# A change to a kernel

A Trainium2 kernel in Tile. Each change is traced through the code before it is run; then its result is given, and at the end why.

## The inputs

From the reference program:

~~~python
D_MODEL = 1024
BATCH = 1
SEQ = 512
DEPTH = 2
GRID_W = 64
CTX_LEN = 256
Q_BLOCK = 128
ROPE_THETA = 10000.0
EPS = 1e-6
N_MOD = 6
N_BRANCH = 3
CONV_DIM = 512
CONV_WIDTH = 31
MLA_HEADS = 8
MLA_Q_RANK = 384
MLA_KV_RANK = 256
MLA_NOPE = 64
MLA_ROPE = 32
MLA_V = 64
MLA_QK = MLA_NOPE + MLA_ROPE
GQA_HEADS = 8
GQA_KV_HEADS = 2
GQA_HEAD_DIM = 64
GQA_GROUP = GQA_HEADS // GQA_KV_HEADS
D_FF = 2816
FFN_CONV_WIDTH = 3
MLA_SCALE = MLA_QK ** -0.5
GQA_SCALE = GQA_HEAD_DIM ** -0.5
SECTION_WIDTHS = (2 * CONV_DIM, MLA_Q_RANK, MLA_KV_RANK, MLA_ROPE,
                  GQA_HEADS * GQA_HEAD_DIM, GQA_KV_HEADS * GQA_HEAD_DIM, GQA_KV_HEADS * GQA_HEAD_DIM,
                  N_BRANCH * D_MODEL)
IN_COLS = 2 * CONV_DIM + MLA_Q_RANK + MLA_KV_RANK + MLA_ROPE + (GQA_HEADS + 2 * GQA_KV_HEADS) * GQA_HEAD_DIM + N_BRANCH * D_MODEL
kernel_name = 'hybrid_conv_mla_gqa_dit_trunk'
~~~

The reference program's inputs, by name, type and shape:

~~~text
x: float32 [1, 512, 1024]
c: float32 [1, 1024]
ctx: float32 [1, 256, 1024]
c_ctx: float32 [1024]
w_mod: float32 [2, 1024, 6144]
b_mod: float32 [2, 6144]
g_norm1: float32 [2, 1024]
g_norm2: float32 [2, 1024]
w_in: float32 [2, 1024, 5536]
b_gate: float32 [2, 3072]
conv_dw_w: float32 [2, 31, 512]
conv_dw_b: float32 [2, 512]
conv_ln_g: float32 [2, 512]
conv_ln_b: float32 [2, 512]
w_conv_out: float32 [2, 512, 1024]
g_q_a: float32 [2, 384]
w_q_b: float32 [2, 384, 768]
g_kv_a: float32 [2, 256]
w_kv_b: float32 [2, 256, 1024]
g_mla_q: float32 [2, 96]
g_mla_k: float32 [2, 96]
w_mla_o: float32 [2, 512, 1024]
g_gqa_q: float32 [2, 64]
g_gqa_k: float32 [2, 64]
w_gqa_o: float32 [2, 512, 1024]
w_out: float32 [2, 1024, 1024]
w_up: float32 [2, 1024, 5632]
ffn_dw_w: float32 [2, 3, 5632]
ffn_dw_b: float32 [2, 5632]
w_down: float32 [2, 2816, 1024]
~~~

## The kernel

This version passes the check below. Parts that the changes do not touch are left out, as marked.

~~~python
from collections import deque
from contextlib import ExitStack
import concourse.bass as bass
import concourse.tile as tile
from concourse import mybir
from concourse._compat import with_exitstack
F32 = mybir.dt.float32
F32R = mybir.dt.float32r
I32 = mybir.dt.int32
AF = mybir.ActivationFunctionType
ALU = mybir.AluOpType
# ... lines 12 to 17 stand in the diff
QK, NOPE, ROPE = 96, 64, 32
DFF = 2816
KF = DFF // 128
GROUPS = [6, 6, 5, 5]
EPS = 1e-6
MLA_SCALE = QK ** -0.5
GQA_SCALE = NOPE ** -0.5
RAW_BUFS, SPLIT_BUFS, BIG_BUFS, HALF_BUFS = 4, 4, 42, 11
LAG = 4
PUMP = (1, 2, 4, 5)
POOL_LO = (2, 5)
DVE_HI, DVE_LO = (0,), (3,)
V_BMOD, V_GN1, V_GN2, V_BG = 0, 48, 56, 64
V_CW, V_CB, V_LG, V_LB = 88, 212, 216, 220
V_GQA, V_GKVA, V_FW, V_FB, V_N = 224, 227, 229, 361, 405
G_MQ, G_MK, G_GQ, G_GK = 0, 96, 192, 256
XS, CS = (0, NX, 0), (NX, NCTX, 1)
XA, XB = (0, NX // 2, 0), (NX // 2, NX // 2, 0)
class Step:
    def __init__(self, blocks, fn, budget):
        self.blocks, self.fn, self.budget = blocks, fn, budget
class Feeder:
    def __init__(self, blocks, load, split):
        self.blocks, self.load, self.split = blocks, load, split
# ... lines 42 to 78 left out
def trunk_kernel(ctx: ExitStack, tc: tile.TileContext, x_t, ctx_t, cc, vec, grow, ident, rope,
# ... lines 80 to 82 left out
    def nm(s):
        uid[0] += 1
        return f"{s}_{uid[0]}"
    const = ctx.enter_context(tc.tile_pool(name="const", bufs=1))
    rawp = ctx.enter_context(tc.tile_pool(name="rawp", bufs=RAW_BUFS))
    hip = ctx.enter_context(tc.tile_pool(name="hip", bufs=SPLIT_BUFS))
    lop = ctx.enter_context(tc.tile_pool(name="lop", bufs=SPLIT_BUFS))
    bigp = ctx.enter_context(tc.tile_pool(name="bigp", bufs=BIG_BUFS))
    pp = ctx.enter_context(tc.tile_pool(name="pp", bufs=HALF_BUFS))
    smp = ctx.enter_context(tc.tile_pool(name="smp", bufs=12))
    psp = ctx.enter_context(tc.tile_pool(name="psp", bufs=8, space=bass.MemoryType.PSUM))
# ... lines 94 to 100 stand in the diff
        return smp.tile([128, 48], F32, tag="sm", name=nm(s))
    def psum(s):
        return psp.tile([128, 512], F32, tag="ps", name=nm(s))
    def dram(s, shape, dt=F32):
        return drp.tile(shape, dt, name=nm(s))
    mm = nc.tensor.matmul
    dma = nc.sync.dma_start
    act = nc.scalar.activation
    V, P = nc.vector, nc.gpsimd
    def cpA(o, i, scale=1.0):
        act(out=o, in_=i, func=AF.Copy, scale=scale)
    def cpV(o, i):
        V.tensor_copy(out=o, in_=i)
    def tt(e, o, a, b, op):
        e.tensor_tensor(out=o, in0=a, in1=b, op=op)
    def stt(o, a, s, b, op0, op1):
        V.scalar_tensor_tensor(out=o, in0=a, scalar=s, in1=b, op0=op0, op1=op1)
    def f(ap):
        return ap.bitcast(F32)
    def warm(func):
# ... lines 121 to 133 stand in the diff
    x_d = [dram("xd", [128, T]) for _ in range(KD)]
    cv_d = [[[dram("cvd", [128, T]) for _ in range(2)] for _ in range(4)] for _ in range(L)]
    og_d = [[[dram("ogd", [128, T]) for _ in range(2)] for _ in range(4)] for _ in range(L)]
# ... lines 137 to 143 stand in the diff
    def WP(ap, n):
        return (ap, n, True, True)
    def R(ap, n):
        return (ap, n, False)
    def wload(blk):
        ap, n = blk[:2]
        r = rawp.tile([128, 1024], F32, tag="raw", name=nm("raw"))
        dma(r[:, 0:n], ap)
        return r
    def wsplit(blk, r):
        n = blk[1]
        hi = hip.tile([128, 1024], F32R, tag="hi", name=nm("hi"))
        lo = lop.tile([128, 1024], F32R, tag="lo", name=nm("lo"))
        cpA(hi[:, 0:n], r[:, 0:n])
# ... lines 158 to 175 stand in the diff
            (wh, wl), (ah, al) = wts[k], acts[k]
            for j, (w, a) in enumerate(((wh, ah), (wh, al), (wl, ah))):
                for p, (c0, cn, _) in pss:
                    mm(p[:, 0:cn], lhsT=w, rhs=a[:, c0:c0 + cn],
                       start=(k == 0 and j == 0), stop=(k == n - 1 and j == 2))
    def ktiles(b, k0, n, m=128):
        hi, lo = b
# ... lines 183 to 200 left out
        for _, p in rsqrt_parts(z, n):
# ... lines 202 to 212 left out
    def bcast(o, r, t0, nt, cp=None):
# ... lines 214 to 223 left out
        def add(self, srcs):
            fresh = [s for s in srcs if s[1] not in self.seen]
            rest = [s for s in srcs if s[1] in self.seen]
            for s, c0, n in fresh:
                act(out=self.acc[:, c0:c0 + n], in_=s, func=AF.Square)
                self.seen.add(c0)
            if rest:
                sq = big("sq")
                for s, c0, n in rest:
                    act(out=sq[:, c0:c0 + n], in_=s, func=AF.Square)
                    tt(V, self.acc[:, c0:c0 + n], self.acc[:, c0:c0 + n], sq[:, c0:c0 + n], ALU.add)
    class Norm:
# ... lines 236 to 240 left out
        def sums(self, ci):
            c0, n, _ = self.chunks[ci]
            self.r[ci] = rstd(colsum(self.ss.acc, c0 // 128, n // 128), n // 128, D)
        def spread(self, ci):
            c0, n, _ = self.chunks[ci]
# ... lines 246 to 248 left out
        def apply(self, ci, ks=range(KD), flush=None):
            l = self.l
            c0, n, s = self.chunks[ci]
# ... lines 252 to 303 left out
    def mod_tail(l, r, m):
# ... lines 305 to 311 left out
        if r in (0, 2):
# ... lines 313 to 315 left out
            stt(am[l][i][:], mods[l][:, o:o + 8, :], 1.0,
                vm[l][:, g:g + 8].unsqueeze(2).to_broadcast([128, 8, 2]), ALU.add, ALU.mult)
    def mod_step(l, r, kt):
        def fn(b):
            if kt == 0:
# ... lines 321 to 327 stand in the diff
                cpA(m[:], p[:])
                bgq.append(None)
                bgq.append((0.5, lambda: mod_tail(l, r, m)))
        add([R(w_mod[(l * 3 + r - 1) * 16 + kt * 2 + h], 1024) for h in range(2)], fn)
    m0 = {}
    def mod_load(j):
        m0[j] = [big("m0") for _ in range(3)]
        for i, t in enumerate(m0[j]):
            n = min(T, 2 * D - i * T)
            dma(t[:, 0:n], w_m0[j, :, i * T:i * T + n])
    def mod_mm(j):
# ... lines 339 to 345 stand in the diff
        return m
    def mod_fin(j, m):
        q, t = psum("modT"), small("modr")
        for c in range(2):
            nc.tensor.transpose(q[:, c * 128:(c + 1) * 128], m[:, c * 128:(c + 1) * 128], idn[:])
        tv, md = t[:, 0:4].rearrange("p (c s) -> p c s", c=2), mods[0][:, j:j + 9:8, :]
        V.tensor_reduce(out=tv, in_=q[:, 0:256].rearrange("p (c g x) -> p c x g", c=2, g=4)[:, :, 0:2, :],
                        axis=AX.X, op=ALU.add)
        tt(V, md, tv, vm[0][:, V_BMOD + j:V_BMOD + j + 9:8].unsqueeze(2).to_broadcast([128, 2, 2]), ALU.add)
        stt(am[0][0][:, j, :], mods[0][:, KD + j, :], 1.0,
# ... lines 356 to 358 left out
        for _ in range(n):
            if bg:
                mod_step(*bg.pop(0))
    st = {}
    def setup():
# ... lines 364 to 369 left out
        dma(cct[:], cc)
        mod_load(0)
        dma(idn[:], ident)
        dma(vm[0][:], vec[0, :, 0:V_BG])
        V.memset(ones[:], 1.0)
        dma(ones_d.rearrange("o (p w) -> (o p) w", w=128), ones[0:T // 128, :])
        V.memset(cs[:], 0.0)
        for m in mxs:
            P.memset(m[:], 0.0)
        st["n1"] = Norm(0, 0, st["X"], [XS, CS])
        n1 = st["n1"] = Norm(0, 0, st["X"], [XS, CS])
        for k in range(KD):
# ... lines 382 to 388 stand in the diff
        st["spread"] = lambda: bcast(n1.rb, n1.r[0], 0, T // 128, cpV)
    def layer(l):
        last = l == L - 1
        qseg = [XS] if last else [XS, CS]
        aseg = [XS, CS]
        n2seg = [XA, XB] if last else [XS, CS]
# ... lines 395 to 412 stand in the diff
            sg = big("sg")
            for p, s in pg:
                act(out=sg[:, s[0]:s[0] + s[1]], in_=p[:, 0:s[1]], func=AF.Sigmoid)
# ... lines 416 to 442 stand in the diff
            tiles = [[(psum("gl"), s) for s in qseg] for _ in range(4)]
            def done(i):
                (glu_a if i % 2 else glu_g)(i // 2, tiles[i])
# ... lines 446 to 449 left out
        def glu_first(b):
            n1, ws = st["n1"], [ktiles(x, 0, KD) for x in b]
            tiles = [[(psum("gl"), s) for s in qseg] for _ in range(4)]
            feeder.kept = list(range(feeder.n_take - 4, feeder.n_take))
# ... lines 454 to 460 stand in the diff
                def fn(_):
                    if j + 3 < KD:
                        mod_load(j + 3)
                    else:
                        feeder.limit = 1 << 30
                    m = mod_mm(j)
                    gemm(tiles[0], ws[0], n1.H, [j - 1])
                    mod_fin(j, m)
                    for ci in range(2):
                        n1.apply(ci, [j], ci == 1)
                    rest(j - 1)
# ... lines 472 to 498 left out
        for j in range(2, 4):
# ... lines 500 to 508 left out
            add([W(w_a[l, 2 * j + 1], 1024)], afn, bud)
        def latent(k, key, segs, gcol, blk):
            def fn(b):
                pz = [(psum("z"), s) for s in segs]
                gemm(pz, ktiles(b[0], 0, KD), st["H"])
                hi, lo = big("zh", F32R), big("zl", F32R)
                g = vcol(gcol + k)
                if k == 0:
                    st[key + "ss"] = SumSq()
                    st[key] = []
                for p, s in pz:
                    c = slice(s[0], s[0] + s[1])
                    act(out=hi[:, c], in_=p[:, 0:s[1]], func=AF.Copy, scale=g)
# ... lines 522 to 528 stand in the diff
        for i in range(2):
            latent(i, "kva", aseg, V_GKVA, 11 + i)
        def tok(wsrc, nb, kper, ncols, nt, evac, pre=None, tb=None):
            acc = {}
            for bi in range(nb):
                def fn(b, bi=bi):
                    H = st["H"]
                    hi, lo = b[0]
                    if bi == 0:
                        acc["p"] = [psum("tk") for _ in range(nt)]
                    if bi == 1 and pre:
                        pre()
                    kk = [k for k in range(bi * kper, min(KD, (bi + 1) * kper))]
                    for t in range(nt):
                        p, tc_ = acc["p"][t], slice(t * 128, (t + 1) * 128)
                        for i, k in enumerate(kk):
                            w = slice(i * ncols, (i + 1) * ncols)
                            hh, hl = H[k][0][:, tc_], H[k][1][:, tc_]
                            for q, (a, ww) in enumerate(((hh, hi[:, w]), (hh, lo[:, w]), (hl, hi[:, w]))):
                                mm(p[:, 0:ncols], lhsT=a, rhs=ww, start=(k == 0 and q == 0),
                                   stop=(k == KD - 1 and q == 2))
                        if bi == nb - 1:
                            evac(t, p)
                n = min(kper, KD - bi * kper) * ncols
                add([W(wsrc(bi, n), n)], fn, tb[bi] if tb else bud)
        def lat_rstd():
            st["rqa"] = rstd(colsum(st.pop("qass").acc, 0, nq), nq, 384)
            st["rkva"] = rstd(colsum(st.pop("kvass").acc, 0, 6), 6, 256)
        def kkv_evac(t, p):
            if t == 0:
                st["gt"] = [big("gt") for _ in range(6)]
            c = cpV if t == 5 else cpA
            c(kr[:, t, :], p[:, 0:32])
            c(st["gt"][t][:, 512:768], p[:, 32:288])
# ... lines 563 to 572 stand in the diff
            v5 = v.rearrange("p t (a b e) -> p t a b e", a=2, b=2)
            s5 = rp[:, :, ROPE:2 * ROPE].rearrange("p t (a b e) -> p t a b e", a=2, b=2)
            for a in range(2):
                for bb in range(2):
                    tt(P, tv[:, :, a, bb, :], v5[:, :, a, 1 - bb, :], s5[:, :, a, bb, :], ALU.mult)
            tt(P, v, v, rp[:, :, 0:ROPE], ALU.mult)
            tt(P, v, v, tmp[:, 0:4 * ROPE].rearrange("p (t e) -> p t e", t=4), ALU.add)
        def rope_tok(e, v, nh, dim, t, off):
            q4 = dim // 4
            rp = st["rp"][:, t * 192:(t + 1) * 192]
            c = rp[:, off:off + dim]
            s = rp[:, off + dim:off + 2 * dim]
            tmp = half("rt")
# ... lines 586 to 594 left out
        def head_ss(view, nh, hd, dst):
            sq = half("hs") if nh * hd <= 512 else big("hs")
            sv = sq[:, 0:nh * hd].rearrange("p (h e) -> p h e", h=nh)
            act(out=sv, in_=view, func=AF.Square)
            V.tensor_reduce(out=dst, in_=sv, axis=AX.X, op=ALU.add)
        def qproj(b):
            qa = st["qa"]
            Q = [big("qm") for _ in range(nq)]
            for t in range(nq):
                p = [psum("qp") for _ in range(2)]
                for k in range(3):
                    hh, hl = qa[k][0][:, t * 128:(t + 1) * 128], qa[k][1][:, t * 128:(t + 1) * 128]
                    hi, lo = b[k]
                    for q, (a, w) in enumerate(((hh, hi), (hh, lo), (hl, hi))):
                        for i in range(2):
                            mm(p[i][:, 0:384], lhsT=a, rhs=w[:, i * 384:(i + 1) * 384],
                               start=(k == 0 and q == 0), stop=(k == 2 and q == 2))
                for i in range(2):
                    (cpA if i else cpV)(Q[t][:, i * 384:(i + 1) * 384], p[i][:, 0:384])
# ... lines 614 to 620 stand in the diff
            def a(t):
# ... lines 622 to 628 stand in the diff
                cpV(r3[:, 0:n].rearrange("p (t h) -> p t h", h=8),
                    st["rqa"][:, 0:nq].unsqueeze(2).to_broadcast([128, nq, 8]))
                v = small("qv")
                tt(V, v[:, :n], ss[0][:, :n], r3[:, :n], ALU.mult)
                tt(V, v[:, :n], v[:, :n], r3[:, :n], ALU.mult)
                V.tensor_scalar(v[:, :n], v[:, :n], 1.0 / QK, EPS, op0=ALU.mult, op1=ALU.add)
                y[0] = rsqrt(v, n)
# ... lines 636 to 642 stand in the diff
                    if t < 4:
                        rope_tok(V, qv[:, :, NOPE:QK], 8, ROPE, t, 0)
                return fn
            bgq.extend((0.9, a(t)) for t in range(nq))
            bgq.append((3.4, b))
            bgq.extend((2.8, c(t)) for t in range(nq))
            g_post()
        def g_post():
            for (c0, nh, g0, ts_) in ((512, 2, G_GK, 6), (0, 8, G_GQ, nq)):
                n = ts_ * nh
                ss, y = [None], [None]
                def view(t, c0=c0, nh=nh):
                    return st["gt"][t][:, c0:c0 + nh * 64].rearrange("p (h e) -> p h e", h=nh)
                def a(t, nh=nh, ss=ss, view=view):
                    def fn():
                        if t == 0:
                            ss[0] = small("gss")
                        head_ss(view(t), nh, 64, ss[0][:, t * nh:(t + 1) * nh])
# ... lines 661 to 665 left out
                def c(t, nh=nh, g0=g0, y=y, view=view):
                    def fn():
                        qv = view(t)
                        for h in range(nh):
                            stt(qv[:, h, :], qv[:, h, :], y[0][:, t * nh + h:t * nh + h + 1], gg[:, g0:g0 + 64],
                                ALU.mult, ALU.mult)
                        if t < 4:
                            rope_tok(V, qv, nh, 64, t, 64)
# ... lines 674 to 677 left out
            def gv_split():
                vg = []
                for i in range(3):
                    a = big("vg", F32R)
                    for e in range(2):
# ... lines 683 to 686 left out
                        cpA(v3[:, :, 0:64], s3)
                        cpA(v3[:, :, 64:65], ones[:, 0:2].unsqueeze(2))
                        tt(V, a[:, o + 130:o + 258].rearrange("p (h e) -> p h e", e=64), s3, f(v3[:, :, 0:64]),
                           ALU.subtract)
# ... lines 691 to 693 left out
        def ln_start(_):
            acc = [st.pop(("cv", j)) for j in range(4)]
# ... lines 696 to 716 stand in the diff
            def e():
                z["rb"] = big("lrb")
                bcast(z["rb"], z["r"], 0, nq)
# ... lines 720 to 732 stand in the diff
                def fn():
                    for i, t in enumerate(z.pop(("o", j))):
                        dma(cv_d[l][j][i][:, :nT], f(t[:, :nT]))
                return fn
            bgq.append((2.6, a))
            bgq.extend((None, None))
            bgq.append((0.1, b))
            bgq.extend((2.1, c(j)) for j in range(4))
            bgq.extend((None, None))
            bgq.append((2.6, d))
            bgq.extend((None, None))
            bgq.append((0.1, e))
# ... lines 745 to 748 left out
            bgq.extend([None, (0, spill(2)), None, (0, spill(3))])
        def gate_spill():
            for d, o in st.get("gs", []):
                dma(d, o)
            st["gs"] = []
        def gate(i):
            br, m = i % 3, i // 3
            def fn(b):
                gate_spill()
                pz = [(psum("gt"), s) for s in qseg]
                gemm(pz, ktiles(b[0], 0, KD), st["H"])
                for p, s in pz:
# ... lines 761 to 767 stand in the diff
        for i in range(24):
            gate(i)
            if i < 22:
                bg_step()
        def attn_pre(_):
            st.pop("H"), st.pop("ln")
            gate_spill()
        add([], attn_pre)
        def kvproj(b):
# ... lines 777 to 781 left out
            K = [big("km") for _ in range(6)]
            VT = []
            for t in range(6):
                pk, pv = psum("pk"), psum("pv")
                for p, c0 in ((pk, 0), (pv, 512)):
                    for k in range(2):
                        hh, hl = kva[k][0][:, t * 128:(t + 1) * 128], kva[k][1][:, t * 128:(t + 1) * 128]
                        hi, lo = b[k]
# ... lines 790 to 796 stand in the diff
                v3 = va[:, 0:520].rearrange("p (h e) -> p h e", e=65)
                p3 = pv.rearrange("p (h e) -> p h e", e=64)
                act(out=v3[:, :, 0:64], in_=p3, func=AF.Copy, scale=r[:, t:t + 1])
                cpA(v3[:, :, 64:65], ones[:, 0:8].unsqueeze(2))
                stt(va[:, 520:712].rearrange("p (h e) -> p h e", e=64), p3[:, 0:3, :], r[:, t:t + 1],
                    f(v3[:, 0:3, 0:64]), ALU.mult, ALU.subtract)
                o = 320 * (t % 2)
                stt(vc_[:, o:o + 320].rearrange("p (h e) -> p h e", e=64), p3[:, 3:8, :], r[:, t:t + 1],
                    f(v3[:, 3:8, 0:64]), ALU.mult, ALU.subtract)
                VT.append((va, vc_, o))
                A.prologue(t + 1)
            st["K"], st["VT"] = K, VT
            k_post()
        add([W(w_kvb[l, k], 1024) for k in range(2)], kvproj)
        def k_post():
            K, r = st["K"], st["rkva"]
            z = {}
            def a(t):
# ... lines 815 to 821 stand in the diff
                sr, sq = small("krs"), half("krq")
                z["sr"] = sr
# ... lines 824 to 826 left out
                tt(P, kr[:], kr[:], gg[:, G_MK + NOPE:G_MK + QK].unsqueeze(1).to_broadcast([128, 6, ROPE]), ALU.mult)
                rope_kr()
                st.pop("rp")
            def b1():
                r3, s3, v = small("rkb"), small("skb"), small("kv")
# ... lines 832 to 834 left out
                tt(V, v[:], z["ss"][:], r3[:], ALU.mult)
                tt(V, v[:], v[:], r3[:], ALU.mult)
                tt(V, v[:], v[:], s3[:], ALU.add)
                V.tensor_scalar(v[:], v[:], 1.0 / QK, EPS, op0=ALU.mult, op1=ALU.add)
            def b2():
# ... lines 840 to 846 stand in the diff
                def rope():
                    tt(P, kv[:, :, NOPE:QK], kr[:, t, :].unsqueeze(1).to_broadcast([128, 8, ROPE]),
                       z["y"][:, yt].unsqueeze(2).to_broadcast([128, 8, ROPE]), ALU.mult)
                return [(0.4, nope), (0.4, rope)]
            bgq.extend((0.6, a(t)) for t in range(6))
            bgq.extend([(0.6, b), (0.8, b1)] + rsqrt_parts(z, 48) + [(0.2, b2)])
            for t in range(6):
                bgq.extend(c(t))
        def transp(dst, src, t0, n, rows):
            p = psum("tp")
            for i in range(n):
                nc.tensor.transpose(p[0:rows, i * 128:(i + 1) * 128], src(t0 + i), idn[:])
            dst(p, slice(t0 * 128, (t0 + n) * 128), n * 128)
        class Head:
# ... lines 861 to 873 left out
            def mcat(self, x):
                mx = mxs[0 if x else 1]
                n = 4 if x else 2
                mv = mx.rearrange("p (a b) -> p a b", b=32)[:, 0:n, 0]
# ... lines 878 to 880 left out
                else:
                    cpV(mv, m3[:, :, 0])
# ... lines 883 to 889 stand in the diff
        class GHead(Head):
            scale = GQA_SCALE
            def __init__(self, h):
                self.idx = self.h = h
                self.kv = h // 4
            def trans_a(self):
                h, kv = self.h, self.kv
                if h % 4 == 0:
                    kk, kl = big("kk", F32R), big("kl", F32R)
                    def ksrc(t):
                        return st["gt"][t][:, 512 + 64 * kv:576 + 64 * kv]
                    def kdst(p, c, n):
                        cpA(kk[0:64, c], p[0:64, 0:n])
                        tt(V, kl[0:64, c], p[0:64, 0:n], f(kk[0:64, c]), ALU.subtract)
# ... lines 904 to 910 stand in the diff
                h = self.h
                qs, q2 = big("qs", F32R), big("q2", F32R)
# ... lines 913 to 915 left out
                def dst(p, c, n):
                    cpA(qs[0:64, c], p[0:64, 0:n])
                    tt(V, qs[64:128, c], p[0:64, 0:n], f(qs[0:64, c]), ALU.subtract)
                transp(dst, src, 0, 4, 64)
                if not last:
                    transp(dst, src, 4, 2, 64)
                dma(f(q2[0:64, :nT]), f(qs[0:64, :nT]))
# ... lines 923 to 928 left out
            def v(self, t):
                a, o = st["vg"][t]
                kv = self.kv
                return a[:, o + 65 * kv:o + 65 * kv + 65], a[:, o + 130 + 64 * kv:o + 194 + 64 * kv]
        class MHead(Head):
            scale = MLA_SCALE
            def __init__(self, h):
                self.idx, self.h = h + 8, h
            def mk(self, srct, hi, lo, nt):
                def src(t):
                    return srct[t][:, self.h * QK:(self.h + 1) * QK]
                def dst(p, c, n):
                    cpA(hi[0:QK, c], p[0:QK, 0:n])
                    tt(V, lo[0:QK, c], p[0:QK, 0:n], f(hi[0:QK, c]), ALU.subtract)
                transp(dst, src, 0, 4, QK)
                if nt > 4:
# ... lines 945 to 951 stand in the diff
                self.mk(st["Q"], self.qh, self.ql, nq)
            def maxq(self, t):
                return self.qh[0:QK, t * 128:(t + 1) * 128], self.kh[0:QK, :]
            def mrow(self, c):
                return self.qh[96:97, c]
            def passes(self, kc, qc):
                return ((self.kh[0:QK, kc], self.ql[0:QK, qc]), (self.kl[0:QK, kc], self.qh[0:QK, qc]),
                        (self.kh[0:97, kc], self.qh[0:97, qc]))
# ... lines 960 to 964 left out
        class Attention:
# ... lines 966 to 1008 left out
            def pv(self, hd, u, pr):
                t, x = u
                _, hi, lo = pr
# ... lines 1012 to 1094 left out
            def run(self, _):
# ... lines 1096 to 1098 left out
                for g in range(len(seq) + LAG):
# ... lines 1100 to 1126 left out
                    if 2 <= h < 16:
                        if last and i == 0:
                            self.norm2(h - 2)
                        if i == (3 if last else 2) and not (last and h == 15):
                            self.norm3(h - 2)
                        if i == (4 if last else 3) and not (last and h == 15):
                            self.norm4(h - 2)
                    if last and h == 16 and i == 0:
                        self.norm3(13)
                    if last and h == 16 and i == 2:
                        self.norm4(13)
# ... lines 1138 to 1147 stand in the diff
                    if h == 13 and i == nu - 1:
                        st.pop("Q"), st.pop("K")
# ... lines 1150 to 1179 left out
        def merge_a(m):
            def fn(b):
                if m == 0:
                    st["mg"] = []
                if m + 1 < KD:
                    gates_a(m + 1)
                if m > 0:
                    gates_b(m)
                g = st.pop(("ga", m))
                tot = big("mt")
                for i, (br, acts) in enumerate(((0, st["cvo"]), (2, st["ogo"]))):
                    pss = [(psum("bx"), s) for s in qseg]
                    gemm(pss, ktiles(b[0], 4 * i, 4), acts)
                    if (m, i) == (0, 0):
                        st["A"].quick_a(15)
                    tmp = tot if i == 0 else big("mu")
                    for p, s in pss:
                        c = slice(s[0], s[0] + s[1])
                        tt(V, tmp[:, c], p[:, 0:s[1]], g[br, s[2]][:, 0:s[1]], ALU.mult)
                tt(P, tot[:, :nT], tmp[:, :nT], tot[:, :nT], ALU.add)
                st["tot", m] = tot
                if m == KD - 1:
                    st.pop("cvo"), st.pop("ogo")
            add([W(w_br[l, m, :, 0:1024], 1024)], fn)
        def merge_b(m):
            def fn(b):
                g = st.pop(("gb", m))
                tot, tmp = st.pop(("tot", m)), big("mu")
                pss = [(psum("bx"), s) for s in qseg]
                gemm(pss, ktiles(b[0], 0, 4), st["om"])
                hi, lo = big("mh", F32R), big("ml", F32R)
                for p, s in pss:
                    c = slice(s[0], s[0] + s[1])
                    tt(V, tmp[:, c], p[:, 0:s[1]], g[1, s[2]][:, 0:s[1]], ALU.mult)
                    tt(V, tot[:, c], tmp[:, c], tot[:, c], ALU.add)
                    cpA(hi[:, c], tot[:, c])
                    tt(V if m == 7 else P, lo[:, c], tot[:, c], f(hi[:, c]), ALU.subtract)
                st["mg"].append((hi, lo))
                if m >= KD - 2:
                    X = st.setdefault("X", [])
                    for k in range(4 * (m - KD + 2), 4 * (m - KD + 3)):
                        t = big("x")
                        if l == 0:
                            dma(t[:, 0:NX], x_t[k * 128:(k + 1) * 128, :])
                            dma(t[:, NX:T], ctx_t[k * 128:(k + 1) * 128, :])
                        else:
                            dma(t[:, :nT], x_d[k][:, :nT])
                        X.append(t)
                if m == 0:
                    warm(AF.Silu)
                if m == KD - 1:
                    st.pop("om")
                    st["nn"] = Norm(l, 1, st["X"], n2seg)
# ... lines 1233 to 1251 left out
                def fn(b):
                    acts = st[key][:nk]
                    pz = [[(psum("pz"), s) for s in qseg] for _ in range(2)]
                    ws = [ktiles(b[i], 0, nk) for i in range(2)]
                    for i in range(2):
                        gemm(pz[i], ws[i], acts, range(nk - 1))
                    for i in range(2):
                        gemm(pz[i], ws[i], acts, [nk - 1])
                        feeder.release()
                        update(m + i, pz[i], gcol)
                        if norm:
                            st[norm].square(m + i, [0, 1])
                        after(m + i)
                    if m + 2 == KD:
                        on_end()
                add([W(wsrc(m + i), nk * 128) for i in range(2)], fn)
            def quad(m):
                def fn(b):
                    acts = st[key][:nk]
                    ws = [ktiles(b[i], 0, nk) for i in range(4)]
                    N = st[norm]
                    for ci, s in enumerate(segs):
                        for i in range(4):
                            pz = [(psum("pz"), s)]
                            gemm(pz, ws[i], acts)
                            update(m + i, pz, gcol)
                            N.square(m + i, [ci])
                            if ci == 1:
                                after(m + i)
                                if i == 0:
                                    N.sums(0)
                                if i == 1:
                                    N.spread(0)
                                    N.apply(0, range(2))
                                if i == 2:
                                    N.apply(0, range(2, 4))
                                if i == 3:
                                    N.apply(0, range(4, KD))
                                feeder.release()
                    on_end()
# ... lines 1292 to 1303 left out
        def ffn_half(j, i, pz):
            acc = big("fc")
# ... lines 1306 to 1309 left out
            for p, s in pz:
                c0, n = s[0], s[1]
                stt(acc[:, c0 + 1:c0 + n], p[:, 0:n - 1], vcol(o), acc[:, c0 + 1:c0 + n], ALU.mult, ALU.add)
            for p, s in pz:
                c0, n = s[0], s[1]
                stt(acc[:, c0:c0 + n - 1], p[:, 1:n], vcol(o + 2), acc[:, c0:c0 + n - 1], ALU.mult, ALU.add)
            return acc
        def ffn_g(j, pz):
            acc = ffn_half(j, 1, pz)
            act(out=acc[:, :nT], in_=acc[:, :nT], func=AF.Silu)
            st["fg"] = acc
        def ffn_a(j, pz):
            acc, g = ffn_half(j, 0, pz), st.pop("fg")
# ... lines 1323 to 1327 left out
        def up(j):
            if j == 0:
                def fn(b):
                    n2 = st["nn"]
                    tiles, full = [], []
                    for i in range(4):
                        if last:
                            p = psum("up")
                            tiles.append([(p[:, s[0]:s[0] + s[1]], s) for s in n2seg])
                            full.append([(p, XS)])
                        else:
                            full.append([(psum("up"), s) for s in qseg])
                            tiles.append(full[-1])
                    def done(i):
                        (ffn_a if i % 2 else ffn_g)(i // 2, full[i])
                    first_quad(b, n2, tiles, done)
                    st["H2"] = n2.H
                    st.pop("nn")
                add([WP(w_up[l, i], 1024) for i in range(4)], fn)
            elif j > 1:
                def one(i):
                    def fn(b):
# ... lines 1350 to 1356 stand in the diff
        j0 = done = 0
        for gi, gn in enumerate(GROUPS):
            end = gi == len(GROUPS) - 1
            while done < min(KF, j0 + gn + 1):
                up(done)
                done += 1
            def after_d(m, end=end):
                x = st["X"][m]
# ... lines 1365 to 1371 stand in the diff
                def ending(_):
                    st.pop("H2")
                    if not last:
                        warm(AF.Sigmoid)
                        st["n1"] = Norm(1, 0, st["X"], aseg)
                add([], ending)
            project(lambda m, j0=j0, gn=gn: w_dn[l, m, :, j0 * 128:(j0 + gn) * 128], gn, "G", 40,
                    "n1" if end and not last else None, aseg, after_d, end_d)
            j0 += gn
    setup()
    bg += [(0, r, kt) for r in (1, 2) for kt in range(KD)]
    bg += [(1, r, kt) for r in range(3) for kt in range(KD)]
    for l in range(L):
        layer(l)
# ... lines 1386 to 1392 stand in the diff
def _prep(i):
    import numpy as np
    def kt(w, k, n):
        l = w.shape[0]
        return w.reshape(l, k, 128, n // 128, 128).transpose(0, 3, 2, 1, 4).reshape(l, n // 128, 128, k * 128)
    def pk(v, k):
        return v.reshape(L, k, 128).transpose(0, 2, 1)
    w_in = i["w_in"]
    o = np.cumsum([0, 2 * CD, 384, 256, ROPE, 512, 128, 128, 3 * D])
# ... lines 1402 to 1415 left out
    tok = np.arange(NX)
# ... lines 1417 to 1466 left out
~~~

## The check

Each version is built for the chip and then run in the instruction-level simulator with its race detector on. The run must end, and the outputs must be finite and agree with the reference within bounds. A version can fail by a data race, a semaphore race, a deadlock, NaN or inf, wrong values, a read of memory that it has not written, or a refusal by the build. The simulator fills memory that was never written with NaN and refuses most reads of bytes that still belong to an earlier tile. Tile gives a tile its slot at its first write; tiles of one tag take their slots in the order in which the code first writes them, while other ready work may be reordered; a deadlock over slots is found when the kernel is built.

## Change 1, to the kernel above

~~~diff
--- before.py
+++ after.py
@@ -12,6 +12,9 @@
 AX = mybir.AxisListType
 L, D, NX, NCTX = 2, 1024, 512, 256
 T = NX + NCTX
+CGAP = 15
+TC = T + CGAP
+TW = TC + 1
 KD = D // 128
 CW, CD = 31, 512
 NH = 8
@@ -94,7 +97,7 @@
     drp = ctx.enter_context(tc.tile_pool(name="drp", bufs=1, space=bass.MemoryType.DRAM))
     ctx.enter_context(tc.manual_schedule())
     def big(s, dt=F32):
-        return bigp.tile([128, T], dt, tag="big", name=nm(s))
+        return bigp.tile([128, TW], dt, tag="big", name=nm(s))
     def half(s, dt=F32):
         return pp.tile([128, 512], dt, tag="half", name=nm(s))
     def small(s):
@@ -121,13 +124,13 @@
         act(out=small("warm")[:, 0:1], in_=ones[:, 0:1], func=func)
     idn = const.tile([128, 128], F32, name="idn")
     ones = const.tile([128, 128], F32, name="ones")
-    cs = const.tile([128, KD, 32], F32, name="cs")
-    vct = const.tile([128, V_N], F32, name="vct")
+    cs = const.tile([128, 2 * KD + 30], F32, name="cs")
+    vct = const.tile([128, V_N - V_BG], F32, name="vct")
     vm = [const.tile([128, V_BG], F32, name=f"vm{l}") for l in range(L)]
     gg = const.tile([128, 320], F32, name="gg")
     mods = [const.tile([128, 48, 2], F32, name=f"mods{l}") for l in range(L)]
     am = [[const.tile([128, KD, 2], F32, name=f"am{l}{i}") for i in range(2)] for l in range(L)]
-    mxs = [const.tile([128, 128], F32, name=f"mxs{i}") for i in range(2)]
+    mxs = [const.tile([128, 128 - 64 * i], F32, name=f"mxs{i}") for i in range(2)]
     kr = const.tile([128, 6, ROPE], F32, name="kr")
     cct = const.tile([128, KD, 2], F32, name="cct")
     gate_d = [[[dram("gd", [128, T]) for _ in range(3)] for _ in range(KD)] for _ in range(L)]
@@ -137,7 +140,7 @@
     ones_d = dram("ones", [1, T])
     s_d = [[dram("sd", [2, T]) for _ in range(16)] for _ in range(L)]
     steps = []
-    def add(blocks, fn, budget=(0, 0)):
+    def add(blocks, fn, budget=0):
         steps.append(Step(blocks, fn, budget))
     def W(ap, n):
         return (ap, n, True)
@@ -158,18 +161,14 @@
         tt(P if len(blk) > 3 else V, lo[:, 0:n], r[:, 0:n], f(hi[:, 0:n]), ALU.subtract)
         return hi, lo
     feeder = Feeder([], wload, wsplit)
-    bgq, cvq = deque(), deque()
-    def pump(bv, bp):
+    bgq = deque()
+    def pump(bv):
         while bgq and bv > 0:
             x = bgq.popleft()
             if x is None:
                 break
             x[1]()
             bv -= x[0]
-        while cvq and bp > 0:
-            c, fn = cvq.popleft()
-            fn()
-            bp -= c
     def gemm(pss, wts, acts, kts=None):
         n = len(wts)
         for k in (range(n) if kts is None else kts):
@@ -321,7 +320,7 @@
                 mod_ps[0] = psum("mod")
             p = mod_ps[0]
             for j in range(4):
-                mm(p[32 * j:32 * j + 32, :], lhsT=cs[:, kt, :], rhs=b[j // 2][:, (j % 2) * 512:(j % 2 + 1) * 512],
+                mm(p[32 * j:32 * j + 32, :], lhsT=cs[:, 2 * kt:2 * kt + 32], rhs=b[j // 2][:, (j % 2) * 512:(j % 2 + 1) * 512],
                    start=(kt == 0), stop=(kt == KD - 1), tile_position=(0, 32 * j))
             if kt == KD - 1:
                 m = half("mrow")
@@ -339,7 +338,7 @@
         p, ts = psum("mod"), m0.pop(j)
         for kk in range(KD):
             g = kk % 4
-            mm(p[32 * g:32 * g + 32, 0:256], lhsT=cs[:, kk, :], rhs=ts[kk // 3][:, (kk % 3) * 256:(kk % 3 + 1) * 256],
+            mm(p[32 * g:32 * g + 32, 0:256], lhsT=cs[:, 2 * kk:2 * kk + 32], rhs=ts[kk // 3][:, (kk % 3) * 256:(kk % 3 + 1) * 256],
                start=(kk < 4), stop=(kk >= 4), tile_position=(0, 32 * g))
         m = half("mrow")
         cpA(m[:, 0:256], p[:, 0:256])
@@ -382,7 +381,7 @@
             n1.square(k, [0, 1])
         sg = small("sg")
         act(out=sg[:, 0:16], in_=cct[:].rearrange("p a b -> p (a b)"), func=AF.Sigmoid)
-        tt(V, cs[:, :, 0:2], cct[:], sg[:, 0:16].rearrange("p (a b) -> p a b", b=2), ALU.mult)
+        tt(V, cs[:, 0:2 * KD].rearrange("p (a b) -> p a b", b=2), cct[:], sg[:, 0:16].rearrange("p (a b) -> p a b", b=2), ALU.mult)
         n1.r[0] = n1.r[1] = rstd(colsum(n1.ss.acc, 0, T // 128), T // 128, D)
         mod_fin(0, mod_mm(0))
         n1.rb = big("rb")
@@ -395,18 +394,22 @@
         nq = 4 if last else 6
         nT = NX if last else T
         vv = vct
-        bud, tbud, gbud = ((3.0, 2.5), (1.0, 1.3), (4.0, 3.5)) if last else ((4.5, 5.0), (1.0, 1.9), (6.0, 6.0))
+        bud, gbud = (3.3, 4.4) if last else (5.0, 5.7)
+        nC = NX if last else TC
         def vcol(o):
-            return vv[:, o:o + 1]
+            return vv[:, o - V_BG:o - V_BG + 1]
+        def cseg(s):
+            c0 = s[0] + (CGAP if s[0] else 0)
+            return slice(c0, c0 + s[1])
         def gain_load(_):
-            dma(vct[:], vec[l])
+            dma(vct[:], vec[l, :, V_BG:V_N])
         if l > 0:
             add([], gain_load)
         def late_loads(_):
             dma(gg[:], grow[l:l + 1, :].to_broadcast([128, 320]))
             tt(V, gg[:, G_MQ:G_MQ + NOPE], gg[:, G_MQ:G_MQ + NOPE], gg[:, G_MK:G_MK + NOPE], ALU.mult)
             st["rp"] = big("rp")
-            dma(st["rp"][:], rope)
+            dma(st["rp"][:, :T], rope)
             if l == 0:
                 dma(vm[1][:], vec[1, :, 0:V_BG])
         def glu_g(j, pg):
@@ -416,27 +419,21 @@
             st["sg"] = sg
         def glu_a(j, pa):
             sg, y, acc = st.pop("sg"), big("y"), big("acc")
-            onpool = j in (1, 2)
             for p, s in pa:
                 c = slice(s[0], s[0] + s[1])
-                tt(V, y[:, c], p[:, 0:s[1]], sg[:, c], ALU.mult)
-                act(out=acc[:, c], in_=y[:, c], func=AF.Identity,
-                    scale=vcol(V_CW + j * CW + CW // 2), bias=vcol(V_CB + j))
+                tt(V, y[:, cseg(s)], p[:, 0:s[1]], sg[:, c], ALU.mult)
+            if not last:
+                P.memset(y[:, NX:NX + CGAP], 0.0)
+            act(out=acc[:, :nC], in_=y[:, :nC], func=AF.Identity,
+                scale=vcol(V_CW + j * CW + CW // 2), bias=vcol(V_CB + j))
             def tap(i):
                 def fn():
                     d = i - CW // 2
-                    w = vcol(V_CW + j * CW + i)
-                    tmp = big("ct") if onpool else None
-                    for s in qseg:
-                        a0, a1 = s[0] + max(0, -d), s[0] + s[1] - max(0, d)
-                        if tmp is None:
-                            stt(acc[:, a0:a1], y[:, a0 + d:a1 + d], w, acc[:, a0:a1], ALU.mult, ALU.add)
-                        else:
-                            cpA(tmp[:, a0:a1], y[:, a0 + d:a1 + d], w)
-                            tt(P, acc[:, a0:a1], acc[:, a0:a1], tmp[:, a0:a1], ALU.add)
+                    a0, a1 = max(0, -d), nC - max(0, d)
+                    stt(acc[:, a0:a1], y[:, a0 + d:a1 + d], vcol(V_CW + j * CW + i), acc[:, a0:a1],
+                        ALU.mult, ALU.add)
                 return fn
-            cost = nT / 768.0 * (1.9 if onpool else 1.06)
-            (cvq if onpool else bgq).extend((cost, tap(i)) for i in range(CW) if i != CW // 2)
+            bgq.extend((0.2 + nC / 940.0, tap(i)) for i in range(CW) if i != CW // 2)
             st["cv", j] = acc
         def glu0(b):
             n1 = st["n1"]
@@ -454,7 +451,7 @@
             st.pop("spread")()
             for j in range(1, 4):
                 mod_load(j)
-            dma(vct[:], vec[0])
+            dma(vct[:], vec[0, :, V_BG:V_N])
             for ci in range(2):
                 n1.apply(ci, [0], ci == 1)
             def step(j):
@@ -522,7 +519,7 @@
                     stt(lo[:, c], p[:, 0:s[1]], g, f(hi[:, c]), ALU.mult, ALU.subtract)
                 st[key + "ss"].add([(p[:, 0:s[1]], s[0], s[1]) for p, s in pz])
                 st[key].append((hi, lo))
-            add([W(w_a[l, blk], 1024)], fn, (bud[0] - 1.5, bud[1]))
+            add([W(w_a[l, blk], 1024)], fn, bud - 1.0)
         add([], late_loads)
         for i in range(3):
             latent(i, "qa", qseg, V_GQA, 8 + i)
@@ -563,10 +560,11 @@
         def gq_evac(t, p):
             (cpA if t % 2 else cpV)(st["gt"][t][:, 0:512], p[:])
         tok(lambda bi, n: w_kkv[l, :, bi * 864:bi * 864 + n], 3, 3, 288, 6, kkv_evac,
-            tb=(tbud, tbud, (0.0, 0.0)))
-        tok(lambda bi, n: w_gq[l, bi], 4, 2, 512, nq, gq_evac, lat_rstd, ((0.0, 0.0), tbud, tbud, tbud))
+            tb=(4.0, 4.0, 1.0))
+        tok(lambda bi, n: w_gq[l, bi], 4, 2, 512, nq, gq_evac, lat_rstd,
+            (2.5, 0.3, 2.5, 1.5) if last else (4.0, 0.5, 4.5, 2.5))
         def rope_kr():
-            rp = st["rp"].rearrange("p (t c) -> p t c", c=192)
+            rp = st["rp"][:, :T].rearrange("p (t c) -> p t c", c=192)
             q4, tmp = ROPE // 4, half("rt")
             tv = tmp[:, 0:4 * ROPE].rearrange("p (t a b e) -> p t a b e", t=4, a=2, b=2)
             v = kr[:, 0:4, :]
@@ -614,7 +612,7 @@
             st["Q"] = Q
             st.pop("qa")
             q_post()
-        add([W(w_qb[l, k], 768) for k in range(3)], qproj)
+        add([W(w_qb[l, k], 768) for k in range(3)], qproj, 4.0 if last else 6.0)
         def q_post():
             n = nq * 8
             ss, y = [None], [None]
@@ -622,7 +620,7 @@
                 def fn():
                     if t == 0:
                         ss[0] = small("qss")
-                    head_ss(st["Q"][t].rearrange("p (h e) -> p h e", h=8), 8, QK, ss[0][:, t * 8:t * 8 + 8])
+                    head_ss(st["Q"][t][:, :T].rearrange("p (h e) -> p h e", h=8), 8, QK, ss[0][:, t * 8:t * 8 + 8])
                 return fn
             def b():
                 r3 = small("rqb")
@@ -636,7 +634,7 @@
                 tt(V, y[0][:, :n], y[0][:, :n], r3[:, :n], ALU.mult)
             def c(t):
                 def fn():
-                    qv = st["Q"][t].rearrange("p (h e) -> p h e", h=8)
+                    qv = st["Q"][t][:, :T].rearrange("p (h e) -> p h e", h=8)
                     for h in range(8):
                         stt(qv[:, h, :], qv[:, h, :], y[0][:, t * 8 + h:t * 8 + h + 1], gg[:, G_MQ:G_MQ + QK],
                             ALU.mult, ALU.mult)
@@ -696,21 +694,20 @@
             z = {}
             def a():
                 t0, t1 = big("la"), big("lb")
-                tt(V, t0[:, :nT], acc[0][:, :nT], acc[3][:, :nT], ALU.add)
-                tt(V, t1[:, :nT], acc[1][:, :nT], acc[2][:, :nT], ALU.add)
-                tt(V, t0[:, :nT], t0[:, :nT], t1[:, :nT], ALU.add)
+                tt(V, t0[:, :nC], acc[0][:, :nC], acc[3][:, :nC], ALU.add)
+                tt(V, t1[:, :nC], acc[1][:, :nC], acc[2][:, :nC], ALU.add)
+                tt(V, t0[:, :nC], t0[:, :nC], t1[:, :nC], ALU.add)
                 z["s"] = t0
             def b():
                 z["pm"] = [(psum("mu"), s) for s in qseg]
                 for p, s in z["pm"]:
-                    mm(p[:, 0:s[1]], lhsT=ones[:], rhs=z["s"][:, s[0]:s[0] + s[1]], start=True, stop=True)
+                    mm(p[:, 0:s[1]], lhsT=ones[:], rhs=z["s"][:, cseg(s)], start=True, stop=True)
                 z["ss"] = SumSq()
             def c(j):
                 def fn():
                     for p, s in z["pm"]:
-                        cc_ = slice(s[0], s[0] + s[1])
-                        stt(acc[j][:, cc_], p[:, 0:s[1]], -1.0 / CD, acc[j][:, cc_], ALU.mult, ALU.add)
-                    z["ss"].add([(acc[j][:, s[0]:s[0] + s[1]], s[0], s[1]) for s in qseg])
+                        stt(acc[j][:, cseg(s)], p[:, 0:s[1]], -1.0 / CD, acc[j][:, cseg(s)], ALU.mult, ALU.add)
+                    z["ss"].add([(acc[j][:, cseg(s)], s[0], s[1]) for s in qseg])
                 return fn
             def d():
                 z["r"] = rstd(colsum(z["ss"].acc, 0, nq), nq, CD)
@@ -720,13 +717,16 @@
             def g(j):
                 def fn():
                     a_, sg = acc[j], [half("lsg") for _ in qseg]
+                    b_ = a_
                     hi, lo = big("ch", F32R), big("cl", F32R)
-                    stt(a_[:, :nT], a_[:, :nT], vcol(V_LG + j), z["rb"][:, :nT], ALU.mult, ALU.mult)
-                    for (c0, n, i), t in zip(qseg, sg):
-                        act(out=t[:, 0:n], in_=a_[:, c0:c0 + n], func=AF.Sigmoid, bias=vcol(V_LB + j))
-                        stt(a_[:, c0:c0 + n], a_[:, c0:c0 + n], vcol(V_LB + j), t[:, 0:n], ALU.add, ALU.mult)
-                    cpA(hi[:, :nT], a_[:, :nT])
-                    tt(P, lo[:, :nT], a_[:, :nT], f(hi[:, :nT]), ALU.subtract)
+                    for s, t in zip(qseg, sg):
+                        c0, n, _ = s
+                        stt(b_[:, c0:c0 + n], a_[:, cseg(s)], vcol(V_LG + j), z["rb"][:, c0:c0 + n],
+                            ALU.mult, ALU.mult)
+                        act(out=t[:, 0:n], in_=b_[:, c0:c0 + n], func=AF.Sigmoid, bias=vcol(V_LB + j))
+                        stt(b_[:, c0:c0 + n], b_[:, c0:c0 + n], vcol(V_LB + j), t[:, 0:n], ALU.add, ALU.mult)
+                    cpA(hi[:, :nT], b_[:, :nT])
+                    tt(P, lo[:, :nT], b_[:, :nT], f(hi[:, :nT]), ALU.subtract)
                     z["o", j] = hi, lo
                 return fn
             def spill(j):
@@ -761,7 +761,7 @@
                     o = half("go")
                     act(out=o[:, 0:s[1]], in_=p[:, 0:s[1]], func=AF.Sigmoid, bias=vcol(V_BG + br * KD + m))
                     st["gs"].append((gate_d[l][m][br][:, s[0]:s[0] + s[1]], o[:, 0:s[1]]))
-                if not (bgq or cvq or st.get("ln")):
+                if not (bgq or st.get("ln")):
                     st["ln"] = True
                     ln_start(None)
             add([W(w_gate[l, br * KD + m], 1024)], fn, gbud)
@@ -790,7 +790,7 @@
                         for q, (a, w) in enumerate(((hh, hi), (hh, lo), (hl, hi))):
                             mm(p[:], lhsT=a, rhs=w[:, c0:c0 + 512], start=(k == 0 and q == 0),
                                stop=(k == 1 and q == 2))
-                cpA(K[t].rearrange("p (h e) -> p h e", h=8)[:, :, 0:NOPE], pk.rearrange("p (h e) -> p h e", h=8))
+                cpA(K[t][:, :T].rearrange("p (h e) -> p h e", h=8)[:, :, 0:NOPE], pk.rearrange("p (h e) -> p h e", h=8))
                 if t % 2 == 0:
                     vc_ = big("vc", F32R)
                 va = big("va", F32R)
@@ -815,7 +815,7 @@
                 def fn():
                     if t == 0:
                         z["ss"] = small("kss")
-                    head_ss(K[t].rearrange("p (h e) -> p h e", h=8)[:, :, 0:NOPE], 8, NOPE,
+                    head_ss(K[t][:, :T].rearrange("p (h e) -> p h e", h=8)[:, :, 0:NOPE], 8, NOPE,
                             z["ss"][:, t * 8:t * 8 + 8])
                 return fn
             def b():
@@ -840,7 +840,7 @@
                 z["yr"] = small("kyr")
                 tt(V, z["yr"][:], z["y"][:], z["r3"][:], ALU.mult)
             def c(t):
-                kv, yt = K[t].rearrange("p (h e) -> p h e", h=8), slice(t * 8, t * 8 + 8)
+                kv, yt = K[t][:, :T].rearrange("p (h e) -> p h e", h=8), slice(t * 8, t * 8 + 8)
                 def nope():
                     tt(V, kv[:, :, 0:NOPE], kv[:, :, 0:NOPE],
                        z["yr"][:, yt].unsqueeze(2).to_broadcast([128, 8, NOPE]), ALU.mult)
@@ -883,7 +883,7 @@
             def fin(self, x):
                 mx = mxs[0 if x else 1]
                 p = psum("mt")
-                nc.tensor.transpose(p[:, 0:128], mx[:], idn[:])
+                nc.tensor.transpose(p[0:128 if x else 64, 0:128], mx[:], idn[:])
                 for i in range(4 if x else 2):
                     c0 = (0 if x else 512) + i * 128
                     cpA(self.mrow(slice(c0, c0 + 128)), p[32 * i:32 * i + 1, 0:128], -1.0)
@@ -904,7 +904,7 @@
                         cpV(kk[64:128, c], f(kk[0:64, c]))
                     transp(kdst, ksrc, 0, 4, 64)
                     transp(kdst, ksrc, 4, 2, 64)
-                    dma(f(kl[64:65, :]), ones_d)
+                    dma(f(kl[64:65, :T]), ones_d)
                     st["gk"] = kk, kl
                 self.kk, self.kl = st["gk"]
             def trans_b(self):
@@ -945,7 +945,7 @@
                     transp(dst, src, 4, 2, QK)
             def trans_a(self):
                 self.kh, self.kl = big("kh", F32R), big("kl", F32R)
-                dma(f(self.kh[96:97, :]), ones_d)
+                dma(f(self.kh[96:97, :T]), ones_d)
                 self.mk(st["K"], self.kh, self.kl, 6)
             def trans_b(self):
                 self.qh, self.ql = big("qh", F32R), big("ql", F32R)
@@ -1138,10 +1138,10 @@
                     if not last and 1 <= h < 15 and i == nu - 1:
                         self.norm2(h - 1)
                     if h < 6 and i in PUMP:
-                        pump(0.3, 0)
+                        pump(0.3)
                     if h == 6 and i == 0:
                         while bgq:
-                            pump(1e9, 0)
+                            pump(1e9)
                     if h == 8 and i == LAG:
                         for k in ("gt", "vg", "gk"):
                             st.pop(k)
@@ -1350,7 +1350,7 @@
                         pz = [(psum("up"), s) for s in qseg]
                         gemm(pz, ktiles(b[0], 0, KD), st["H2"])
                         (ffn_a if i else ffn_g)(j, pz)
-                    add([W(w_up[l, 2 * j + i], 1024)], fn, (1, 0))
+                    add([W(w_up[l, 2 * j + i], 1024)], fn, 1)
                 one(0)
                 one(1)
                 bg_step()
@@ -1365,7 +1365,7 @@
                 if end and last:
                     dma(out[m * 128:(m + 1) * 128, :], x[:, :NX])
                 elif end:
-                    dma(x_d[m][:], x[:])
+                    dma(x_d[m][:], x[:, :T])
             def end_d(gn=gn, end=end):
                 del st["G"][:gn]
             if end:
@@ -1386,7 +1386,7 @@
     feeder.blocks = [b for s in steps for b in s.blocks]
     for s in steps:
         b = feeder.take(len(s.blocks))
-        pump(*s.budget)
+        pump(s.budget)
         s.fn(b)
         while feeder.n_done < feeder.n_take:
             feeder.release()
~~~

### Trace

**Step 1. Hunks in order.**
- Constants: `CGAP = 15`, `TC = 783`, `TW = 784`.
- `big` widens from 768 to 784 columns (tag `big`, 42 slots).
- `cs` becomes `[128, 46]`, `vct` 341 columns, `mxs[1]` 64 columns.
- `add`/`pump`: one scalar budget; `cvq` is gone.
- The mod matmuls take `cs[:, 2*kt:2*kt+32]`; the setup product writes columns 0:16 of `cs`.
- `layer`: new budgets, `nC`, `vcol` shifted by `V_BG`, `cseg`; `vct` and `rp` loads sliced.
- `glu_a`: `y` and `acc` gain a 15-column gap, all taps on the Vector engine, Pool zeroes the gap.
- Budgets of the latents, `tok`, `qproj`, gates and `up` change.
- `Q`, `K`, `rp`, ones rows and the `x_d` store are cut to `:T`.
- LayerNorm reads through `cseg`; `g(j)` compacts in place.
- `fin` transposes 64 columns for `mxs[1]`.

**Step 2. SBUF space.** Bytes per partition, new version:
- `raw`, `hi`, `lo`: 3 × 4 × 4096 = 49152.
- `big`: 42 × 3136 = 131712.
- `half`: 11 × 2048 = 22528.
- `sm`: 12 × 192 = 2304.
- Constants: `idn` 512, `ones` 512, `cs` 184, `vct` 1364, `vm` 512, `gg` 1280, `mods` 768, `am` 256, `mxs` 768, `kr` 768, `cct` 64, together 6988.

The total is 212684. Padding to 32 bytes adds 8 for `cs` and 12 for `vct`: 212704. The Trainium skill's SBUF page gives 224 KiB less 16 KiB of descriptor scratch, about 208 KiB. It fits with about 100 bytes left.

**Step 3. `cs` windows.** For kt = 0 the window is 0:32, for kt = 3 it is 6:38, for kt = 7 it is 14:46, the last column of 46. Columns 0 and 1 of each window are the two values of tile kt, because the setup writes `cs[:, 0:2 * KD]` viewed as `(a b)` with b = 2. The other 30 columns hold later tiles or zeros from `V.memset(cs[:], 0.0)`, so at most PSUM rows 2 to 15 of each strip change from zero to finite leftovers. Does anything sum them? `mod_fin` keeps `[:, :, 0:2, :]` after the transpose and reduces over g only. The body of `mod_tail` is left out, so its selection is not visible.

**Step 4. `vct` and `vcol`.** `vcol(V_BG)` is column 0. The last index, 404, maps to 340 of 341. Both loads take `V_BG:V_N`, 341 columns. `vcol(V_GQA)` is 160, inside. The values below `V_BG` come from `vm`, whose load `0:V_BG` is unchanged.

**Step 5. The convolution.** Layer 0: XS writes `y` 0:512, CS gives `cseg` 527:783, and Pool zeroes 512:527. Are all 783 columns written before the ACT pass over `y[:, :nC]`? Yes, 512 + 15 + 256 = 783; Tile orders the Pool memset before the ACT read through the tile's dependencies.
Tap i = 0: d = -15, output 15:783 from `y` 0:768. Output column 527 reads 512, a zero.
Tap i = 16: d = 1, output 0:782 from 1:783; column 511 reads 512, zero.
Tap i = 30: d = 15, output 0:768 from 15:783; column 511 reads 526, zero, and column 527 reads 542, a context value.
Fifteen zero columns are exactly the reach of 31 taps, so the segments stay apart. The gap columns of `acc` hold finite mixtures nobody needs. In the last layer `nC` is 512 with one segment and no memset. Column 783 is never read here.

**Step 6. LayerNorm.** `a` sums 0:783, all written by ACT. The matmul reads 0:512 and 527:783 into separate banks, at most 512 columns each. `c(j)` subtracts the mean on those slices and squares them into chunks 0 and 512 of the `SumSq` tile.

**Step 7. The in-place compaction in `g(j)`.** `b_ = a_`, so the CS `stt` reads `a_[:, 527:783]` and writes `a_[:, 512:768]`. Does a write destroy data still to be read? Element k reads 527 + k and writes 512 + k; an ascending stream reads every column before it is overwritten. The Trainium skill's VectorE page warns that partial overlap breaks when a 2-port mode splits the pattern in halves. That needs a single source; here `a_` and `z["rb"]` are two fp32 SBUF streams, and the 16-bit 2x_1P mode is excluded too. The operation streams one element at a time. The earlier XS pass wrote only 0:512, below 527. The following `act`, `stt`, `cpA` and Pool subtract use compact columns.

**Step 8. Other users of `big`.** `Q`, `K` and `rp` views are cut to 768 before splitting by 96 or 192. `mod_load` writes 768, 768 and 512. The ones rows and `x_d` match their DRAM shapes. One printed line still spans the whole tile: `maxq` returns `self.kh[0:QK, :]`, now 784 wide with 16 columns never written. Its consumer is left out. A bank takes 512 columns, so it must slice; whether by fixed bounds is not visible.

**Step 9. `mxs`.** `mcat` views `mxs[1]` as two blocks of 32 and takes n = 2. The transpose of `[128, 64]` writes `p[0:64, 0:128]`; reads are at partitions 0 and 32. With x true all four rows 0, 32, 64 and 96 exist.

**Step 10. Queue and slots.** All printed budgets are scalars, and no `cvq` remains. Layer 0 taps cost 0.2 + 783/940 = 1.03 each, 120 of them, about 124. At `kkv_evac` the live `big` tiles are roughly `H` 16, `qa` 6, `kva` 4, `rp` 1, `acc` 4, `gt` 6, two `SumSq`, and the unfinished `y`. With the left-out `gfn` steps taken at `bud`, about 50 taps are done by then, so three `y` remain: 42 of 42. By `qproj` about 70 taps are done, two `y` remain and the `SumSq` tiles are gone, leaving slots for the first `Q`, after which PE finishes `qa` and frees six. Tight, yet no cycle is shown.

`attn_pre` pops `ln`, so `bgq` must empty within the 24 gates. They give 24 × 5.7 = 137 plus overshoot. Remaining taps are near 50, `q_post` adds 25.6, and `g_post`, partly left out, adds perhaps 35. That empties around gate 20 or before. In the last layer 24 × 4.4 = 106 stands against a smaller load. What is left of LayerNorm runs at the latest in `while bgq: pump(1e9)`.

**Step 11. Weighing.** No printed line shows a fault. The remaining doubts are the full-width `maxq`, the tight slots, and any builder rule on overlap. The riskiest new access is the shifted in-place `stt`, closed by its second tensor `z["rb"]`, which rules out the split mode. The gap is closed by `P.memset(y[:, NX:NX + CGAP], 0.0)`. The forecast is a pass.

Verdict before the run: it passes the check (chance of passing: 75 in 100).

### Result

The version deadlocked.

~~~text
DeadlockException: Deadlock detected!
Tile mx_846_4692 (needed by I-4693, InstMatmult from kernel.py::867) is waiting for a slot of tag 'ps' of pool 'psp' (bufs=8); all of that tag's slots are held by mod_613_3618, mx_833_4651, mx_834_4654, mx_845_4689, oc_843_4678, ox_792_4519, st_829_4639, st_839_4670.
Tile ch_827_4629 (needed by I-4637, InstActivation from kernel.py::114) is waiting for a slot of tag 'big' of pool 'bigp' (bufs=42); all of that tag's slots are held by acc_268_803, acc_277_872, acc_287_997, acc_300_1128, gt_357_1636, gt_358_1637, gt_359_1638, gt_360_1639, gt_361_1640, gt_362_1641, kk_695_4171, kl_696_4172, km_706_4224, km_707_4225, km_708_4226, km_709_4227, km_710_4228, km_711_4229, lrb_822_4616, q2_729_4298, q2_798_4536, qm_394_1937, qm_395_1938, qm_396_1939, qm_397_1940, qm_398_1941, qm_399_1942, qs_728_4297, qs_797_4535, rp_304_1141, va_715_4246, va_718_4266, va_735_4328,  [cut]
If the tiles on a line above must be live at the same time, raise bufs= for their tag or give some of them another tag.
  line 1462, in kernel: with _tile.TileContext(nc) as tc:
~~~

## Trying a fix

The `big` line of the message waits for `ch_827`, so `g(j)` of the LayerNorm runs inside attention. The 33 printed holders, list cut, include four `acc`, `lrb_822`, six each of `gt`, `qm`, `km`, and two heads' `qs` and `q2`. The change moved all 120 taps to `bgq`: about 52 remain at the gates, 54 units. `q_post` adds 25.6 and `g_post` likely 30 to 40. At 5.7 per gate `ln_start` comes near gate 19. Its `None` entries each end a pump, so likely a dozen pumps are needed and about five remain. `PUMP` then resumes it among K and VT. The last layer, at 4.4, has the same slip. The repair can empty `bgq` by about gate 10. Raising only the early gates leaves the later pacing of `ch` and `cl` alone.

~~~diff
--- before.py
+++ after.py
@@ -765,5 +765,5 @@
                     st["ln"] = True
                     ln_start(None)
-            add([W(w_gate[l, br * KD + m], 1024)], fn, gbud)
+            add([W(w_gate[l, br * KD + m], 1024)], fn, gbud * (3 if i < 9 else 1))
         for i in range(24):
             gate(i)
~~~

Nine gates now offer 9 x 17.1 = 154 units in layer 0 and 119 in the last, against roughly 120 and 80 queued. LayerNorm should start by gate 9 and finish before `attn_pre`, releasing `acc` and `lrb`. The `None` entries keep `g(j)` behind the raised gates. The risk is the `big` count while `H` lives: 37 tiles plus `lrb`, `ch` and `cl`, tighter if `vg` is already written, and the left-out costs and spills. Chance of passing: 66 in 100.

The patched version passed the check.

The run confirms that draining the queue earlier cures the deadlock; the patched version was not run on a chip. It gives up the change's lighter pacing of early gates, in both layers together, so neither is proven alone. The factor 3 and "near gate 19" rest partly on left-out costs. "The change moved all 120 taps to `bgq`" is false: j = 0 and 3 were already there; 60 moved. That the last layer "has the same slip" is not shown: the one message stops at this deadlock, and the run with both layers patched does not test it.

## Why change 1 failed

The rule, from the message and Tile's slot handling: a tile takes a slot at its first write, and the build stops when no slot can be released. `attn_pre` and `kvproj` have budget 0, so what the gates leave of LayerNorm runs from `pump(0.3)` inside attention, or from the drain at head 6. There `cpA(hi[:, :nT], b_[:, :nT])` needs a slot for `ch_827` while the four `acc` still hold theirs until `g(j)` is done with them. The `ps` line is likely a consequence: six of its eight holders carry numbers above I-4637, the activation that waits for `ch_827`. The left-out attention lines would have to show the link.

Before the change, the taps of j = 1 and 2 drained through `cvq` on a budget of their own, and each gate gave `bgq` 6.0 or 4.0. That likely let LayerNorm finish sooner; its order there is not shown.

On a chip. The build stops while the instructions are being ordered, so no program exists and nothing reaches a chip.

The trace in hindsight. Step 10 went wrong in what it concluded from "That empties around gate 20 or before" and "What is left of LayerNorm runs at the latest in `while bgq: pump(1e9)`". It treated an emptied `bgq` as enough, though `ln_start` only begins there, and it counted slots at `kkv_evac` and `qproj` but never in attention.

Its own figure exposed the fault. With a start in the twentieth of the 24 gates, four pumps remain: `a` and a `None`; a `None`; `b` and three `c`; the last `c` and a `None`. `d`, `e` and every `g(j)` are left for attention, beside `acc`, `gt`, `Q`, `K`, value tiles and the heads' tiles, with `rp` still waiting on `k_post` behind them. Most of that sum against `BIG_BUFS` was possible from the printed code; how many heads are live at once stands in left-out lines. "Tight, yet no cycle is shown" closed the step without that sum, and the forecast of a pass in step 11 rested on it.

The patched version leaves `BIG_BUFS` at 42 and passes, so the count of slots suffices once the queue is drained earlier.

To carry over. When a change merges background queues or alters pump budgets, follow the queue, its `None` breaks included, to the step where each late piece runs, and sum the live tiles of its tag there against `bufs`.
